# A change to a kernel

A Trainium2 kernel in raw Bass. Each change is traced through the code before it is run; then its result is given, and at the end why.

## The inputs

From the reference program:

~~~python
D_MODEL = 1024
BATCH = 1
SEQ = 1024
DEPTH = 1
D_HEAD = 64
H_SB = 8
H_DSA = 8
H_IDX = 8
D_IDX = 32
SB_W = H_SB * D_HEAD
DSA_W = H_DSA * D_HEAD
IDX_QW = H_IDX * D_IDX
IN_COLS = 3 * SB_W + 3 * DSA_W + IDX_QW + D_IDX + H_IDX + 2 * D_MODEL
D_FF = 4 * D_MODEL
N_META = 16
BLOCK_Q = 128
K_SEL_MAX = 256
ROPE_THETA = 500000.0
RMS_EPS = 1e-6
kernel_name = "hybrid_stickbreak_dsa_gated"
_drawn_inputs = setup_inputs
def setup_inputs(seed: int = 0) -> dict:
    key = jax.random.key(seed)
    ks = jax.random.split(key, 16)
    nrm = lambda k, shape, scale: jax.random.normal(k, shape, jnp.float32) * scale
    return {
        "x": nrm(ks[0], (BATCH, SEQ, D_MODEL), 1.0),
        "meta_tokens": nrm(ks[1], (N_META, D_MODEL), 1.0),
        "w_in": nrm(ks[2], (DEPTH, D_MODEL, IN_COLS), D_MODEL ** -0.5),
        "b_gate": nrm(ks[3], (DEPTH, 2 * D_MODEL), 0.1),
        "w_branch_sb": nrm(ks[4], (DEPTH, SB_W, D_MODEL), SB_W ** -0.5),
        "w_branch_dsa": nrm(ks[5], (DEPTH, DSA_W, D_MODEL), DSA_W ** -0.5),
        "w_out": nrm(ks[6], (DEPTH, D_MODEL, D_MODEL), D_MODEL ** -0.5),
        "g_mix_pre": 1.0 + nrm(ks[7], (DEPTH, D_MODEL), 0.02),
        "g_mix_post": 1.0 + nrm(ks[8], (DEPTH, D_MODEL), 0.02),
        "w_mlp_in": nrm(ks[9], (DEPTH, D_MODEL, D_FF), D_MODEL ** -0.5),
        "w_mlp_out": nrm(ks[10], (DEPTH, D_FF, D_MODEL), D_FF ** -0.5),
        "g_mlp_pre": 1.0 + nrm(ks[11], (DEPTH, D_MODEL), 0.02),
        "g_mlp_post": 1.0 + nrm(ks[12], (DEPTH, D_MODEL), 0.02),
    }
def setup_inputs(seed=0):
    import zlib
    import numpy as np
    out = dict(_drawn_inputs(seed))
    spreads = {}
    factors = {'g_mix_post': 30.502, 'g_mlp_pre': 38.498, 'g_mlp_post': 63.238}
    for name, (base, spread) in spreads.items():
        noise = np.random.default_rng([zlib.crc32(name.encode()), seed]).standard_normal(out[name].shape)
        drawn = base * np.exp(spread * noise) if base else spread * noise
        out[name] = __import__('jax').numpy.asarray(drawn.astype(out[name].dtype))
    for name, factor in factors.items():
        out[name] = (out[name] * factor).astype(out[name].dtype)
    return out
~~~

## The kernel

This version passes the check below. Parts that the changes do not touch are left out, as marked.

~~~python
import itertools
from contextlib import ExitStack
import numpy as np
import concourse.bass as bass
from concourse import mybir
F32, F32R, BF16, I32 = mybir.dt.float32, mybir.dt.float32r, mybir.dt.bfloat16, mybir.dt.int32
ALU, ACT = mybir.AluOpType, mybir.ActivationFunctionType
ds = bass.ds
P = 128
D = 1024
SEQ = 1024
META = 16
T = META + SEQ
KT = D // P
H, DH = 8, 64
# ... lines 16 to 19 left out
NB = SEQ // P
# ... lines 21 to 23 left out
KEYS = [META + P * (i + 1) for i in range(NB)]
# ... lines 25 to 33 left out
UNITS = [("iA", 0), ("iB", 0), ("iC", 0), ("rq", 0), ("rk", 0)]
UNITS += [(kind, p) for p in range(4) for kind in ("k", "q", "v")]
UNITS += [("nq", p) for p in range(3)] + [("nk", p) for p in range(3)]
UNITS += [("v", p) for p in range(4, 8)] + [("g", p) for p in range(2 * KT)]
U_STEP = 11
assert len(UNITS) == U_BRANCH
SB, DS = 0, 1
ROPED = ("iA", "rq", "rk")
THIRDS = [(0, 348), (348, 696), (696, T)]
HALVES = [(META, META + HALF), (META + HALF, T)]
CHUNK = [(u, c0, c1) for u, (kind, p) in enumerate(UNITS) for c0, c1 in (HALVES if kind in ("iB", "rq", "q", "nq", "g") else THIRDS)]
NC_ALL = len(CHUNK)
FIRST_CHUNK = [min(n for n in range(NC_ALL) if CHUNK[n][0] == u) for u in range(U_BRANCH)]
LAST_CHUNK = [max(n for n in range(NC_ALL) if CHUNK[n][0] == u) for u in range(U_BRANCH)]
NC_STEP = FIRST_CHUNK[U_STEP]
ROPE_NO = {n: k for k, n in enumerate(n for n in range(NC_ALL) if UNITS[CHUNK[n][0]][0] in ROPED)}
LO_NO = {n: k for k, n in enumerate(n for n in range(NC_ALL) if UNITS[CHUNK[n][0]][0] not in ("v", "g"))}
CPU = {"iA": LAST_CHUNK[0] + 1}
STORES = []
for n_ in range(NC_ALL):
    kind_ = UNITS[CHUNK[n_][0]][0]
    dmas_ = {"iA": 8, "iC": 4, "v": 1, "g": 1}.get(kind_, 2)
    STORES.append(dmas_ + (STORES[n_ - 2] if n_ >= 2 else 0))
def even_chunks(keys):
    n = -(-keys // HALF)
    step = -(-keys // (2 * n)) * 2
    return [(c * step, min((c + 1) * step, keys)) for c in range(n)]
ZCH = [even_chunks(keys) for keys in KEYS]
CH = [(i, c0, c1) for i in range(1, NB) for c0, c1 in ZCH[i]]
NCH = len(CH)
def groups(i):
    tiles = [(0, META, 0)] + [(c + 1, P, META + c * P) for c in range(i + 1)]
    return [tiles[g:g + 4] for g in range(0, len(tiles), 4)]
BLOCKS = (7, 0, 6, 1, 5, 2, 4, 3)
PAIRS = ((6, 7), (0, 1), (4, 5), (2, 3))
PT_A, PT_B = 17 * P, 9 * P
def pair_of(j):
    t, g, i = JOBS[j]
    return 4 * g + next(n for n, p in enumerate(PAIRS) if i in p)
def pt_at(i, slot):
    if (i, slot) in ((7, 8), (3, 4)):
        return 2 * P * slot
    return 2 * P * slot + P * (i % 2)
def pieces(g):
    h, cuts = 8 * g, []
    for n, (start, halves) in enumerate(((5, 2), (7, 1), (9, 2), (11, 1))):
        e, o = PAIRS[n]
        slots = list(range(o + 2))
        if halves == 2:
            m = (len(slots) + 1) // 2
            cuts += [(h + start, 1, 4 * g + n, slots[:m]), (h + start + 1, 0, 4 * g + n, slots[m:])]
        else:
            cuts += [(h + start, 0, 4 * g + n, slots)]
    return cuts
# ... lines 88 to 93 stand in the diff
PRODUCTS = [[[], []] for _ in range(NJ + 5)]
PRODUCT_END = {}
for g_ in range(2 * H):
    for step_, part_, k_, slots_ in pieces(g_):
        PRODUCTS[step_][part_].append((k_, slots_))
        PRODUCT_END[k_] = step_
OUT_AT = [[k_ for k_, step_ in PRODUCT_END.items() if step_ == j_] for j_ in range(NJ + 6)]
TPN, TP_BANK = {}, []
def tp_take(key, j):
    TPN[key] = len(TP_BANK)
    TP_BANK.append(min((4, 5, 6), key=lambda b: max([n for n, x in enumerate(TP_BANK) if x == b], default=-1)))
for half_ in range(2):
    tp_take(("v", 0, half_), 0)
for j_ in range(NJ + 3):
    if 2 <= j_ < NJ + 2:
        for g_ in range(len(groups(JOBS[j_ - 2][2]))):
            tp_take(("p", j_ - 2, g_), j_)
    if j_ % NB == 4 and j_ // NB + 1 < 2 * H:
        for half_ in range(2):
            tp_take(("v", j_ // NB + 1, half_), j_)
    if j_ in PAIR_AT:
        for half_ in range(2):
            tp_take(("r", PAIR_AT.index(j_), half_), j_)
R_GROUPS = sorted(n_ for key_, n_ in TPN.items() if key_[0] == "r")
SB_GROUPS = sorted(n_ for key_, n_ in TPN.items() if key_[0] == "p" and key_[1] < NJ // 2 and key_[2] < 2)
SB_NO = {n_: k_ for k_, n_ in enumerate(SB_GROUPS)}
HI_NO = [n_ - sum(r_ < n_ for r_ in R_GROUPS + SB_GROUPS) for n_ in range(len(TP_BANK))]
DVE_NO = [n_ - sum(r_ < n_ for r_ in SB_GROUPS) for n_ in range(len(TP_BANK))]
SB_LAST = [SB_NO.get(TPN["p", j_, min(1, len(groups(JOBS[j_][2])) - 1)]) for j_ in range(NJ)]
TP_PREV = [max([m_ for m_ in range(n_) if TP_BANK[m_] == b_], default=None) for n_, b_ in enumerate(TP_BANK)]
W_AT = FIRST_CHUNK[3] + 1
INDEX_AT = [[[] for _ in range(KT)] for _ in range(NC_STEP)]
slots_ = [(n_, k_) for n_ in range(FIRST_CHUNK[4], NC_STEP) for k_ in range(KT)]
for m_ in range(HI * NCH):
    n_, k_ = slots_[m_ * len(slots_) // (HI * NCH)]
    INDEX_AT[n_][k_].append(m_)
def work(j):
    keys = [KEYS[JOBS[x_][2]] if 0 <= x_ < NJ else 0 for x_ in (j, j - 2)]
    return 0.89 * keys[0] + 0.9 * keys[1] + 245 * sum(len(x_[1]) for part_ in PRODUCTS[j] for x_ in part_) + 600
def dve_work(j):
    return 3.5 * KEYS[JOBS[j - 1][2]] + 300 if j >= 1 else 0
STEPS = NJ // 2
left_ = [(n_, k_) for n_ in range(NC_STEP, NC_ALL) for k_ in range(KT)]
cost_ = lambda n: 3 * (CHUNK[n][2] - CHUNK[n][1]) * 0.4435
per_step = (sum(cost_(n_) for n_, _ in left_) + sum(work(j_) for j_ in range(STEPS))) / STEPS
FILL, due_, spent_ = [], 0.0, 0.0
for j_ in range(NJ + 5):
    parts_ = []
    for part_ in range(2):
        if j_ < STEPS:
            due_ += (per_step - work(j_)) / 2
        got_ = []
        while left_ and j_ < STEPS and (spent_ < due_ or (j_ == STEPS - 1 and part_ == 1)):
            got_.append(left_.pop(0))
# ... lines 148 to 153 left out
END_STEP = {CHUNK[n_][0]: j_ for j_ in range(NJ + 5) for part_ in ENDS[j_] for n_ in part_}
END_STEP.update({u_: -1 for u_ in range(U_STEP)})
HEAD_UNITS = [[5 + 3 * (g_ // 2) + k_ for k_ in range(3)] for g_ in range(H)]
HEAD_UNITS += [[3, 4] + list(range(17, 23)) + [23 + g_ // 2] for g_ in range(H)]
# ... lines 158 to 160 left out
SEARCH = [[max(0.0, dve_step - dve_work(j_)) / 2] * 2 if j_ < SEARCH_STEPS else [0.0, 0.0] for j_ in range(NJ + 6)]
# ... lines 162 to 164 left out
LAST_SUM = [max(3, 7, key=o_.index) for o_ in ORDER]
# ... lines 166 to 193 left out
B_STEPS = [(j_, part_) for j_ in range(RELOAD[3] + 6, NJ - 2) for part_ in range(2)]
B_FILL = [[[], []] for _ in range(NJ + 6)]
for n_ in range(4 * PARTS):
    j_, part_ = B_STEPS[n_ * len(B_STEPS) // (4 * PARTS)]
    B_FILL[j_][part_].append(divmod(n_, 4))
B_ENDS = [[[m_ for m_, h_ in part_ if h_ == 3] for part_ in parts_] for parts_ in B_FILL]
B_STARTS = [[m_ for part_ in parts_ for m_, h_ in part_ if h_ == 0] for parts_ in B_FILL]
# ... lines 201 to 219 left out
def build(nc, x, meta, w_units, b_gate, g_pre, g_post, g_mlp_pre, g_mlp_post, ident, strict, fill,
          rope_i, rope_d, out):
    with ExitStack() as ctx:
# ... lines 223 to 230 left out
        q_d, k_d = [scratch(f"q_d{t}", 2, H * DH, SEQ) for t in range(2)], [scratch(f"k_d{t}", 2, H * DH, T) for t in range(2)]
        v_d, iq_d, ik_d = scratch("v_d", 2 * H * DH, T), scratch("iq_d", 2, HI * DI, SEQ), scratch("ik_d", 2, DI, T)
        def head_rows(d, half, g):
            if g < H:
                return d[SB][half, g * DH:(g + 1) * DH, :]
            return d[DS][half].rearrange("(d h) t -> h d t", h=H)[g - H]
        g_d, o_d = scratch("g_d", 2 * D, SEQ), scratch("o_d", H, 2 * DH, SEQ)
# ... lines 238 to 402 left out
        with ExitStack() as st:
# ... lines 404 to 420 left out
            or_in, or_sum, or_hi, or_lo = sem("f_orin"), sem("f_orsum"), sem("f_orhi"), sem("f_orlo")
# ... lines 422 to 436 left out
            def o_part(k):
                return bk[7 if k < 4 * H or k % 2 == 0 else 1][:, 0:2 * P]
# ... lines 439 to 441 left out
            def sum_col(j):
                t, g, i = JOBS[j]
                return 128 + 16 * ((g - H) // 2) + 2 * i + g % 2
            block = st.enter_context(nc.Block())
            @block.sync
            def _(sp):
# ... lines 448 to 487 left out
                                     iq_d[g % 2].rearrange("(d h) t -> h d t", h=HI)[h]).then_inc(qi_in[h], 16)
                def load_head(g):
                    s = g % 2
                    if g >= 2:
                        sp.wait_ge(z_ready, Z_END[8 * (g - 1) - 1])
                        sp.wait_ge(tp_ready, TPN["v", g - 1, 1] + 1)
                    elif g == 1:
                        sp.wait_ge(tp_ready, TPN["v", 0, 1] + 1)
                        sp.wait_ge(s_ready, HI * NCH)
                    for half in range(2):
                        rows = slice(64 * half, 64 * half + 64)
                        sp.dma_start(q_st[s][rows].bitcast(F32), head_rows(q_d, half, g)).then_inc(q_in[s], 16)
                        sp.dma_start(k_hi[s][rows].bitcast(F32), head_rows(k_d, 0, g)).then_inc(q_in[s], 16)
                        sp.dma_start(k_lo[s][rows].bitcast(F32), head_rows(k_d, 1, g)).then_inc(q_in[s], 16)
                    sp.dma_start(v_raw[0:DH, :], v_d[g * DH:(g + 1) * DH, 0:T // 2 + 8]).then_inc(v_in, 16)
                    sp.dma_start(v_raw[DH:P, 0:T // 2 - 8], v_d[g * DH:(g + 1) * DH, T // 2 + 8:T]).then_inc(v_in, 16)
                def spill(k):
                    sp.wait_ge(o_free, k + 1)
                    sp.dma_start(o_d[k // 4, :, pair_cols(k)], o_st[:, k % 2]).then_inc(o_spilled[k % 2], 16)
                sp.dma_start(rp_cos[:], rope_i[0]).then_inc(tab_in, 16)
                sp.dma_start(rp_sin[:], rope_i[1]).then_inc(tab_in, 16)
                for u in range(U_STEP):
                    load_unit(sp, u + 2, u % 2)
                    if u == 1:
                        sp.wait_ge(rope_r, CPU["iA"])
                        sp.dma_start(rp_cos[:], rope_d[0]).then_inc(tab_in, 16)
                        sp.dma_start(rp_sin[:], rope_d[1]).then_inc(tab_in, 16)
                    for n in range(FIRST_CHUNK[u], LAST_CHUNK[u] + 1):
                        if n == FIRST_CHUNK[3]:
                            for v in range(3):
                                in_dram(v)
                            for g in range(4):
                                sp.dma_start(ki[32 * g:32 * g + 32].bitcast(F32), ik_d[g // 2]).then_inc(ki_in, 16)
                            load_qi(0)
                        store(n)
                        if 0 <= n - FIRST_CHUNK[3] < HI - 1:
                            load_qi(n - FIRST_CHUNK[3] + 1)
                    if u == 8:
                        for v in (5, 6, 7):
                            in_dram(v)
                        load_head(0)
                def load_gate(m):
                    u, k, c = part_at(m)
                    sp.dma_start(gate_sb[:, m % 2], g_d[k * P:(k + 1) * P, c * HALF:(c + 1) * HALF]).then_inc(gate_sb_in[m % 2], 16)
                def store_part(m):
                    u, k, c = part_at(m)
                    sp.wait_ge(part_gated, m + 1)
                    sp.dma_start(m1_d[k * P:(k + 1) * P, c * HALF:(c + 1) * HALF], m1_st[:, m % 2]).then_inc(m1_out[m % 2], 16)
                    if m + 2 < PARTS:
                        load_gate(m + 2)
                for j in range(NJ + 5):
                    for u in STARTS[j]:
                        load_unit(sp, u + 2, u % 2)
                    for m in B_STARTS[j]:
# ... lines 542 to 556 stand in the diff
                    if j % NB == 1 and j // NB + 1 < 2 * H:
                        g = j // NB + 1
                        for u in HEAD_UNITS[g]:
# ... lines 560 to 565 stand in the diff
                                sp.wait_ge(o_spilled[s], 16 * 4 * (p + 1))
                            if p == 0:
                                in_dram(U_BRANCH - 1)
                            else:
                                sp.wait_ge(or_lo, p)
                            for half in range(2):
                                for g in range(2):
                                    sp.dma_start(o_raw[half][DH * g:DH * g + DH], o_d[2 * p + g, DH * half:DH * half + DH, :]).then_inc(or_in, 16)
            @block.gpsimd
            def _(pool):
                def rest_chunk(n):
                    u = CHUNK[n][0]
                    if n in LO_NO:
                        b, w = n % 2, CHUNK[n][2] - CHUNK[n][1]
                        pool.wait_ge(hi_evac, n + 1)
                        pool.tensor_tensor(stage_lo[:, b, 0:w], stage_lo[:, b, 0:w].bitcast(F32), stage_hi[:, b, 0:w].bitcast(F32),
                                           ALU.subtract).then_inc(lo_evac, 1)
                    if n == LAST_CHUNK[u]:
                        rest_unit(pool, u + 2, u % 2)
                def rest_turned(j):
                    for k, tiles in enumerate(groups(JOBS[j][2])[:2]):
                        raw = a_buf[:, j % 3, 512 * k:512 * k + len(tiles) * P].rearrange("p (c k) -> p c k", c=len(tiles))
                        pool.wait_ge(sb_hi, SB_NO[TPN["p", j, k]] + 1)
                        pool.tensor_tensor(pt_of(pt_lo, j, tiles), raw, pt_of(pt_hi, j, tiles).bitcast(F32), ALU.subtract).then_inc(sb_lo, 1)
                for u in range(U_STEP):
                    rest_unit(pool, u + 2, u % 2)
                for j in range(STEPS + 2):
                    for n in ENDS[j][0]:
                        rest_chunk(n)
                    if j >= 2:
                        rest_turned(j - 2)
                    for n in ENDS[j][1]:
                        rest_chunk(n)
                for j in range(NJ // 2 + 1, NJ + 6):
                    for p in range(4):
                        if j == RELOAD[p] + 1:
                            pool.wait_ge(or_in, 64 * (p + 1))
                            pool.tensor_tensor(o_raw[0][:], o_raw[0][:], o_raw[1][:], ALU.add).then_inc(or_sum, 1)
                        if j == RELOAD[p] + 3:
                            pool.wait_ge(or_hi, p + 1)
                            pool.tensor_tensor(o_lo[:, p, :], o_raw[0][:], o_hi[:, p, :].bitcast(F32), ALU.subtract).then_inc(or_lo, 1)
                    for p in range(3):
                        if j == PAIR_AT[p]:
                            pool.wait_ge(op_hi, p + 1)
                            pool.tensor_tensor(o_lo[:, 4 + p, :], o_pair[p][:], o_hi[:, 4 + p, :].bitcast(F32), ALU.subtract).then_inc(op_lo, 1)
                    for m in B_ENDS[j][0] + B_ENDS[j][1] if j < NJ + 5 else []:
                        if m % 4 == 3:
                            u = part_at(m)[0]
                            rest_unit(pool, u + 2, u % 2)
            @block.tensor
            def _(pe):
                def bank_read(n):
                    kind = UNITS[CHUNK[n][0]][0]
                    if kind in ("v", "g") or n >= NC_STEP:
# ... lines 620 to 637 left out
                def branch_part(m, h):
                    u, k, c = part_at(m)
                    if h == 0:
                        if m == 0:
                            pe.wait_ge(or_lo, 4)
                            bank_read(NC_ALL - 2 + NC_ALL % 2)
                        else:
                            pe.wait_ge(part_gated, m)
                        pe.wait_ge(lo_done, u + 1)
                    for n, (w, a) in enumerate(((w_hi, o_hi), (w_hi, o_lo), (w_lo, o_hi))):
                        mm = pe.matmul(bk[0][:], w[:, u % 2, 4 * (k % 2) + h, :], a[:, h, c * HALF:(c + 1) * HALF], start=h == 0 and n == 0,
                                       stop=h == 3 and n == 2)
                    if h == 3:
                        mm.then_inc(part_mm, 1)
# ... lines 652 to 697 left out
                def turn(j):
# ... lines 699 to 701 left out
                    else:
                        pe.wait_ge(exp_done, j + 1 - NJ // 2)
                    for k, tiles in enumerate(groups(i)):
                        n = TPN["p", j, k]
                        turn_bank(n)
                        for m, (slot, r, col) in enumerate(tiles):
                            mm = pe.transpose(bk[TP_BANK[n]][0:r, m * P:(m + 1) * P], a_buf[:, j % 3, col:col + r], idf[:])
                        mm.then_inc(tp_ready, 1)
                def turn_sums(p):
                    pe.wait_ge(r_spread, p + 1)
                    for half in range(2):
                        n = TPN["r", p, half]
                        turn_bank(n)
                        for m in range(4):
                            i = 4 * half + m
                            mm = pe.transpose(bk[TP_BANK[n]][:, m * P:(m + 1) * P], r_wide[:, i * P:(i + 1) * P], idf[:])
                        mm.then_inc(tp_ready, 1)
                def product(k, slots):
                    g, (e, o) = k // 4, PAIRS[k % 4]
                    hi, lo = pt_hi[k % 2], pt_lo[k % 2]
                    first, last = slots[0] == 0, slots[-1] == o + 1
                    if first and k == 4 * H + 1:
                        bank_read(NC_ALL - 2 + (1 + NC_ALL) % 2)
                    elif first and k:
                        pe.wait_ge(o_free, k if k <= 4 * H else k - 1)
                    for slot in slots:
                        for i in (e, o):
                            if slot % 4 == 0 and slot < i + 2:
                                n = TPN["p", 8 * g + BLOCKS.index(i), slot // 4]
                                if n in SB_NO:
                                    pe.wait_ge(sb_lo, SB_NO[n] + 1)
                                else:
                                    pe.wait_ge(tp_free, DVE_NO[n] + 1)
                        r = META if slot == 0 else P
                        if slot <= e + 1:
                            dst, cols = o_part(k), slice(2 * P * slot, 2 * P * slot + 2 * P)
                        else:
                            dst, cols = o_part(k)[:, P:2 * P], slice(pt_at(o, slot), pt_at(o, slot) + P)
                        for w in (hi, lo):
                            mm = pe.matmul(dst, v_hl[0:r, g % 2, slot, :], w[0:r, cols], start=slot == 0 and w is hi,
                                           stop=slot == o + 1 and w is lo)
                    if last:
                        mm.then_inc(pv_done, 1)
                for n in range(NC_STEP):
                    for kt in range(KT):
                        project(n, kt)
                        if n == W_AT and kt == 0:
                            pe.wait_ge(hi_evac, LAST_CHUNK[2] + 1)
                            for i in range(NB):
                                mm = pe.transpose(bk[7][:, i * HI:(i + 1) * HI], w_t[:, i * P:(i + 1) * P], idf[0:HI, 0:HI])
                            mm.then_inc(wt_t, 1)
                        for m in INDEX_AT[n][kt]:
                            if m == 0:
                                pe.wait_ge(ki_in, 64)
                            index_score(m)
                pe.wait_ge(s_relu, HI * NCH)
                pe.wait_ge(z_tp, 3)
                values(0)
# ... lines 760 to 771 stand in the diff
                        values(j // NB + 1)
                    if j in PAIR_AT:
# ... lines 774 to 779 stand in the diff
                        product(k, slots)
            def value_parts(g, half, n, part):
                d, m = slice(DH * part, DH * part + DH), 5 - half
                src = bk[TP_BANK[n]][:, 0:m * DH].rearrange("p (c d) -> p c d", c=m)
                return (slice(None), g % 2, slice(5 * half, 5 * half + m), d), src
            @block.scalar
            def _(act):
                def evacuate(n):
                    u, c0, c1 = CHUNK[n]
                    kind, p = UNITS[u]
                    b, w = n % 2, c1 - c0
                    act.wait_ge(pj_done, n + 1)
                    if kind in ROPED:
                        r = ROPE_NO[n]
                        if r:
                            act.wait_ge(rope_r, r)
                        act.copy(rp_swp[0:64, 0:w], pj[b][64:P, 0:w])
                        act.copy(rp_swp[64:P, 0:w], pj[b][0:64, 0:w]).then_inc(swapped, 1)
                    if n >= 2:
                        act.wait_ge(stored[b], 16 * STORES[n - 2])
                    if kind in ROPED:
                        act.wait_ge(rope_r, ROPE_NO[n] + 1)
                        act.copy(stage_hi[:, b, 0:w], rp_t1[:, 0:w]).then_inc(hi_evac, 1)
                    elif kind == "v":
                        act.copy(stage_hi[:, b, 0:w].bitcast(F32), pj[b][:, 0:w]).then_inc(hi_evac, 1)
                    elif kind == "g":
                        act.activation(stage_hi[:, b, 0:w].bitcast(F32), pj[b][:, 0:w], ACT.Sigmoid, bias=bg[:, p:p + 1]).then_inc(hi_evac, 1)
                    else:
                        if kind == "iC":
                            m0 = max(c0, META)
                            act.copy(w_t[:, m0 - META:c1 - META], pj[b][96:96 + HI, m0 - c0:w])
                        if u >= U_STEP:
                            act.copy(stage_lo[:, b, 0:w].bitcast(F32), pj[b][:, 0:w])
                        act.copy(stage_hi[:, b, 0:w], pj[b][:, 0:w]).then_inc(hi_evac, 1)
                    if n == LAST_CHUNK[u]:
                        round_unit(act, u + 2, u % 2, (u + 2) // 2)
                def relu(m):
                    _, c0, c1 = CH[m % NCH]
                    act.wait_ge(s_ready, m + 1)
                    if m >= 4:
                        act.wait_ge(s_acc, m - 3)
                    act.activation(relu_b[:, m % 4, 0:c1 - c0], bk[2 + m % 4][:, 0:c1 - c0], ACT.Relu).then_inc(s_relu, 1)
                def sticks(j):
                    t, g, i = JOBS[j]
                    keys = KEYS[i]
                    for m, (c0, c1) in enumerate(ZCH[i]):
                        z = Z_END[j] - len(ZCH[i]) + m
                        src = bk[2 + z % 2][:, 0:c1 - c0]
                        act.wait_ge(z_ready, z + 1)
                        if m == 0 and j >= 3:
                            act.wait_ge(tp_ready, TPN["p", j - 3, len(groups(JOBS[j - 3][2])) - 1] + 1)
                            act.wait_ge(sb_lo, SB_LAST[j - 3] + 1)
                        act.activation(a_buf[:, j % 3, c0:c1], src, ACT.Sigmoid, scale=DH ** -0.5)
                        if m == 0 and j >= 2:
                            act.wait_ge(a_done, j - 1)
# ... lines 835 to 867 left out
                def output(k):
                    g = k // 4
                    act.wait_ge(pv_done, k + 1)
                    if g < H:
# ... lines 872 to 874 left out
                    else:
                        r = DH * (g % 2)
                        act.copy(o_pair[(g - H) // 2][r:r + DH, pair_cols(k)], o_part(k)[0:DH]).then_inc(top_done, 1)
# ... lines 878 to 900 left out
                for j in range(NJ + 5):
                    if j < NJ and JOBS[j][0] == SB:
# ... lines 903 to 907 left out
                    for m in B_ENDS[j][0]:
                        next_unit(m)
                    if 2 <= j < NJ + 2:
                        round_weights(j - 2)
                    if j % NB == 4 and j // NB + 1 < 2 * H:
                        round_values(j // NB + 1)
                    if j < NJ and JOBS[j][0] == DS:
# ... lines 915 to 917 left out
                    for m in B_ENDS[j][1]:
                        next_unit(m)
                    for p in range(4):
                        if j == RELOAD[p] + 3:
                            reload(p)
                    if j > NJ // 2 and j % 16 == 0:
                        spread((j - NJ // 2) // 16 - 1)
                    for k in OUT_AT[j]:
                        output(k)
                    for p in range(3):
                        if j == PAIR_AT[p]:
                            round_pair(p)
            @block.vector
            def _(dve):
# ... lines 932 to 969 left out
                def select():
# ... lines 971 to 1052 left out
                    for b in range(NB):
                        d0 = SOFF[b] + KEYS[b] - P
                        part = sc[:, d0:d0 + P] if b else mask0[:, KEYS[0] - P:KEYS[0]]
                        op(dve.tensor_tensor(part, part, fill_f[:], ALU.add))
# ... lines 1057 to 1067 left out
                def logits(j):
# ... lines 1069 to 1071 left out
                    if j - 2 < NJ // 2:
                        dve.wait_ge(a_done, j - 1)
                    else:
                        dve.wait_ge(exp_done, j - 1 - NJ // 2)
# ... lines 1076 to 1088 left out
                def scale_pair(p):
                    if p < 3:
                        dve.wait_ge(o_free, 4 * H + 8 * (p + 1))
                    else:
                        dve.wait_ge(or_lo, 4)
                    for half in range(2):
                        n = TPN["r", p, half]
                        src, cols = bk[TP_BANK[n]][:], slice(half * HALF, (half + 1) * HALF)
                        dve.wait_ge(tp_ready, n + 1)
                        if p < 3:
                            dve.tensor_tensor(o_pair[p][:, cols], o_pair[p][:, cols], src, ALU.mult).then_inc(tp_free, 1)
                        else:
                            dve.wait_ge(m1_out[half], 16 * KT)
                            dve.tensor_copy(r_last[:, cols], src).then_inc(tp_free, 1)
                def rest_weights(j):
                    t, g, i = JOBS[j]
                    for k, tiles in enumerate(groups(i)):
                        n, m = TPN["p", j, k], len(tiles)
                        if n in SB_NO:
                            continue
                        dve.wait_ge(tp_hi, HI_NO[n] + 1)
                        dve.tensor_tensor(pt_of(pt_lo, j, tiles), bk[TP_BANK[n]][:, 0:m * P].rearrange("p (c k) -> p c k", c=m), pt_of(pt_hi, j, tiles).bitcast(F32),
                                          ALU.subtract).then_inc(tp_free, 1)
                def rest_values(g):
                    for half in range(2):
                        n = TPN["v", g, half]
                        dve.wait_ge(tp_hi, HI_NO[n] + 1)
                        dst, src = value_parts(g, half, n, 1)
                        dve.tensor_tensor(v_hl[dst], src, v_hl[value_parts(g, half, n, 0)[0]].bitcast(F32), ALU.subtract).then_inc(tp_free, 1)
                def gate_part(m):
                    dve.wait_ge(gate_sb_in[m % 2], 16 * (m // 2 + 1))
                    if m >= 2:
                        dve.wait_ge(m1_out[m % 2], 16 * (m // 2))
                    dve.wait_ge(part_mm, m + 1)
                    dve.tensor_tensor(m1_st[:, m % 2], bk[0][:], gate_sb[:, m % 2], ALU.mult).then_inc(part_gated, 1)
                def add_bottom(k):
                    g, r = k // 4, DH * (k // 4 % 2)
                    dst = o_pair[(g - H) // 2][r:r + DH, pair_cols(k)]
                    dve.wait_ge(top_done, k + 1 - 4 * H)
                    dve.tensor_tensor(dst, dst, o_part(k)[DH:P], ALU.add).then_inc(o_free, 1)
                for n in range(NC_STEP):
                    for kt in range(KT):
                        if n == W_AT and kt == 0:
                            dve.wait_ge(wt_t, 1)
                            dve.tensor_copy(w_tok[:], bk[7][:, 0:NB * HI]).then_inc(wt_done, 1)
                            dve.wait_ge(wt_done, 1)
                        for m in INDEX_AT[n][kt]:
                            accumulate(m)
                    rest(n)
                dve.wait_ge(s_relu, HI * NCH)
                for q in range(3):
                    dve.memset(bk[4 + q][:], 0.0).then_inc(z_tp, 1)
                for q in range(2):
                    dve.memset(n_buf[:, q, T:T + 1], 1.0).then_inc(n_one, 1)
                dve.wait_ge(n_one, 2)
                rest_values(0)
                search, spent, due = select(), 0.0, 0.0
                for j in range(NJ + 6):
                    if 1 <= j < NJ + 1 and JOBS[j - 1][0] == SB:
                        stick(j - 1)
                    if j > NJ // 2 and j % 16 == 0:
                        reciprocals((j - NJ // 2) // 16 - 1)
                    if j < NJ and JOBS[j][0] == DS:
                        logits(j)
# ... lines 1153 to 1160 stand in the diff
                    if 2 <= j < NJ + 2:
                        rest_weights(j - 2)
                    for k in (OUT_AT[j - 1] if j else ()):
                        if k >= 4 * H:
                            add_bottom(k)
                    if j % NB == 4 and j // NB + 1 < 2 * H:
                        rest_values(j // NB + 1)
                    if j in PAIR_AT:
                        scale_pair(PAIR_AT.index(j))
# ... lines 1170 to 1176 stand in the diff
                        spent += next(search, 1e9)
        gate = at("gate", [P, 2, 2, SEQ], F32, O_BACK)
        gated = at("gated", [P, 2, 2, SEQ], F32, O_BACK + 16384)
        m_hi = at("m_hi", [P, KT, SEQ], F32R, O_RB)
        m_lo = at("m_lo", [P, KT, SEQ], F32R, O_RB + KT * SEQ * 4)
        O_TOP = O_RB + 2 * KT * SEQ * 4
        f_d = scratch("f_d", FF // 2, 7, P, HALF)
        raw3 = at("raw3", [P, D], F32, O_TOP)
        raw_ring = [raw3[:]] + [w_raw[:, s].rearrange("p k n -> p (k n)") for s in (U_OUT % 2, (U_OUT + 1) % 2)]
        ring_in = [sem(f"t_raw{r}") for r in range(3)]
        V0 = U_OUT + 2
        def load_ring(sp, v):
            sp.wait_ge(lo_done, v - 2)
            r = (v - V0) % 3
            sp.dma_start(raw_ring[r], w_units[v * P:(v + 1) * P, :]).then_inc(ring_in[r], 16)
        def wide(name, off):
            return at(name, [P, D], F32R, off)
        row_hi = [w_hi[:, (U_OUT + k) % 2].rearrange("p k n -> p (k n)") for k in range(2)]
        row_lo = [w_lo[:, (U_OUT + k) % 2].rearrange("p k n -> p (k n)") for k in range(2)]
        row_hi += [wide(f"row_hi{k}", O_XA + (k - 2) * 8192)[:] for k in range(2, KT)]
        row_lo += [wide(f"row_lo{k}", O_XA + (k - 2) * 8192 + 4096)[:] for k in range(2, KT)]
        O_SLOTS, O_MH, O_ML = O_XA + 49152, O_RB, O_RB + KT * SEQ * 4
        HT = KT // 2
        gb = at("gb", [P, 2, D], F32, O_SEL)
        rr, nn = at("rr", [P, 2, D], F32, O_BACK), at("nn", [P, 2, D], F32, O_BACK + 8192)
        t2_raw, t3_raw = (at(n, [P, HT, HALF], F32, O_BACK + 16384 + 8192 * i) for i, n in enumerate(("t2_raw", "t3_raw")))
        m_raw = at("m_raw", [P, KT, SEQ], F32, O_ML)
        t_hi = [at(f"t_hi{i}", [P, HT, HALF], F32R, O_XA + 16384 * i) for i in range(3)]
        t_lo = [at(f"t_lo{i}", [P, HT, HALF], F32R, O_XA + 16384 * i + 8192) for i in range(3)]
        junk_m = at("junk_m", [P, D], F32, O_SLOTS + 12288)
        slot_at = [O_SLOTS, O_SLOTS + 4096, O_SLOTS + 8192, O_W + 8192, O_W + 12288, O_SLOTS + 12288]
        s_hi = [at(f"s_hi{r}", [P, HT, P], F32R, o) for r, o in enumerate(slot_at)]
        s_lo = [at(f"s_lo{r}", [P, HT, P], F32R, o + 2048) for r, o in enumerate(slot_at)]
        unit_at = [O_W, O_W + 4096, O_TOP, O_TOP + 4096, O_BACK + 4096, O_BACK + 8192]
        u_raw = [at(f"u_raw{r}", [P, KT, P], F32, o) for r, o in enumerate(unit_at)]
        s13 = [at(f"s13_{x}", [P, HT, P], F32, O_W + 20480 + 2048 * x) for x in range(2)]
        s24 = [at(f"s24_{x}", [P, HT, P], F32, O_SEL + 4096 + 2048 * x) for x in range(2)]
        def pair_of_tiles(name, off):
            return [at(f"{name}{x}", [P, HALF], F32, off + 2048 * x) for x in range(2)]
        c11, c22 = pair_of_tiles("c11_", O_W + 16384), pair_of_tiles("c22_", O_SEL)
        c12, c21 = pair_of_tiles("c12_", O_BACK), pair_of_tiles("c21_", O_BACK + 20480)
        f_s1, f_s2 = pair_of_tiles("f_s1_", O_BACK + 12288), pair_of_tiles("f_s2_", O_BACK + 24576)
        f_s3, f_s4 = pair_of_tiles("f_s3_", O_BACK + 28672), pair_of_tiles("f_s4_", O_BACK + 16384)
        QP = 4
        f_raw = [at(f"f_raw{r}", [P, QP, HALF], F32, O_ML + 16384 * r) for r in range(2)]
        f_hi = [at(f"f_hi{r}", [P, QP, HALF], F32R, O_XA + 16384 * r) for r in range(2)]
        f_lo = [at(f"f_lo{r}", [P, QP, HALF], F32R, O_XA + 16384 * r + 8192) for r in range(2)]
        v_hi = [at(f"v_hi{r}", [P, QP, HALF], F32R, O_MH + 16384 * r) for r in range(2)]
        v_lo = [at(f"v_lo{r}", [P, QP, HALF], F32R, O_MH + 16384 * r + 8192) for r in range(2)]
        b_raw = {n: at(f"b{n}", [P, QP, HALF], F32, o) for n, o in ((11, O_ML + 8192), (12, O_W), (22, O_TOP), (21, O_BACK + 16384))}
        t13 = at("t13", [P, QP, HALF], F32, O_ML + 24576)
        t24 = at("t24", [P, QP, HALF], F32, O_SEL)
        acc = at("acc", [P, NB, D], F32, O_XA + 32768)
        fin = {4 + n: at(f"fin{n}", [P, D], F32, (O_ML + 8192 + 4096 * n) if n < 2 else O_W + 4096 * (n - 2)) for n in range(4)}
# ... lines 1231 to 1233 left out
        with ExitStack() as st:
# ... lines 1235 to 1248 left out
            w_sum, s_hi_done, s_lo_done, product, copied, added = (sem("m_" + n) for n in ("wsum", "shi", "slo", "prod", "copy", "add"))
# ... lines 1250 to 1280 left out
            def _(sp):
# ... lines 1282 to 1327 left out
                def load_b(n, c):
                    row = (U_MLP + FF + 8 * c) * P
                    part = w_units[row:row + 8 * P, :].rearrange("(q two p) n -> two p q n", two=2, p=P)[n // 10 - 1]
                    sp.dma_start(b_raw[n][:], part[:, :, (n % 10 - 1) * HALF:(n % 10) * HALF]).then_inc(b_in[n], 16)
# ... lines 1332 to 1339 left out
                for g in range(GROUPS):
# ... lines 1341 to 1357 left out
                    else:
                        sp.wait_ge(product, USE[5, b] + 1)
# ... lines 1360 to 1373 left out
                    if g + 1 == GROUPS:
                        sp.wait_ge(product, USE[3, b] + 1)
# ... lines 1376 to 1386 left out
                sp.wait_ge(product, N1)
# ... lines 1388 to 1456 left out
            def _(pe):
# ... lines 1458 to 1495 left out
                def inner(k):
# ... lines 1497 to 1538 left out
                    mm.then_inc(product, 1)
# ... lines 1540 to 1581 left out
            def _(act):
# ... lines 1583 to 1586 left out
                def round_first(k):
# ... lines 1588 to 1593 left out
                    if k >= RING:
                        act.wait_ge(product, k - RING + 1)
# ... lines 1596 to 1598 left out
                def round_second(i, h):
# ... lines 1600 to 1602 left out
                    else:
                        act.wait_ge(product, USE[3 if i else 5, FF // 2 - 1] + 1)
# ... lines 1605 to 1683 left out
                def inner_out(k):
                    p, j = FIRST[k]
                    g, x = j // 2, j % 2
                    act.wait_ge(product, k + 1)
# ... lines 1688 to 1749 left out
            def _(dve):
# ... lines 1751 to 1868 left out
                def inner_add(k):
# ... lines 1870 to 1872 left out
                    dve.wait_ge(product, k + 1)
# ... lines 1874 to 1903 left out
                def t_sums(i):
# ... lines 1905 to 1915 left out
                    if free in SECOND:
                        dve.wait_ge(vl, 2 * (SECOND.index(free) + 1))
                    elif p == 5:
                        dve.wait_ge(product, USE[3, FF // 2 - 1] + 1)
# ... lines 1920 to 2011 left out
def kernel(x, meta_tokens, w_in, b_gate, w_branch_sb, w_branch_dsa, w_out, g_mix_pre, g_mix_post,
# ... lines 2013 to 2032 left out
    units += [cols([(H * d + h, c + DH * h + d) for h in range(H) for d in range(16)]) for c in (1536, 2048)]
    for p in range(4):
        units += [unit(w_in, c + P * p) for c in (512, 0, 1024)]
    units += [cols([(H * d + h, c + DH * h + 16 + 16 * n + d) for h in range(H) for d in range(16)]) for c in (1536, 2048) for n in range(3)]
# ... lines 2037 to 2051 left out
    freq_d = np.repeat(np.arange(8), H)
# ... lines 2053 to 2068 left out
~~~

## The check

Each version is built for the chip and then run in the instruction-level simulator with its race detector on. The run must end, and the outputs must be finite and agree with the reference within bounds. A version can fail by a data race, a semaphore race, a deadlock, NaN or inf, wrong values, a read of memory that it has not written, or a refusal by the build. The simulator fills memory that was never written with NaN and refuses most reads of bytes that still belong to an earlier tile.

## Change 1, to the kernel above

~~~diff
--- before.py
+++ after.py
@@ -88,6 +88,7 @@
 JOBS = [(t, H * t + h, i) for t in (SB, DS) for h in range(H) for i in BLOCKS]
 NJ = len(JOBS)
 Z_END = list(itertools.accumulate(len(ZCH[i]) for _, _, i in JOBS))
+SECOND_HALF = NJ // 2 + 2
 NZ_SB = Z_END[NJ // 2 - 1]
 RELOAD = [NJ // 2 + 6 + 4 * p_ for p_ in range(4)]
 PAIR_AT = [NJ // 2 + 16 * (p_ + 1) + 4 for p_ in range(3)] + [NJ + 1]
@@ -542,15 +543,9 @@
                         if m % 4 == 0:
                             u = part_at(m)[0]
                             load_unit(sp, u + 2, u % 2)
-                    if j == RELOAD[3] + 4:
-                        sp.wait_ge(or_lo, 4)
-                        load_gate(0)
-                        load_gate(1)
                     for part in range(2):
                         for n in ENDS[j][part]:
                             store(n)
-                        for m in B_ENDS[j][part]:
-                            store_part(m)
                     for k in OUT_AT[j]:
                         if k < 4 * H:
                             spill(k)
@@ -560,6 +555,12 @@
                             assert END_STEP[u] < j, (u, END_STEP[u], j)
                             in_dram(u)
                         load_head(g)
+                    for m in B_ENDS[j - 1][0] + B_ENDS[j - 1][1] if j else []:
+                        store_part(m)
+                    if j == RELOAD[3] + 4:
+                        sp.wait_ge(or_lo, 4)
+                        load_gate(0)
+                        load_gate(1)
                     for p in range(4):
                         if j == RELOAD[p]:
                             for s in range(2):
@@ -760,12 +761,11 @@
                 for j in range(NJ + 5):
                     if j < NJ:
                         scores(j)
-                    for k, slots in PRODUCTS[j][0]:
-                        product(k, slots)
+                    if j < SECOND_HALF:
+                        for k, slots in PRODUCTS[j][0]:
+                            product(k, slots)
                     for n, kt in FILL[j][0]:
                         project(n, kt)
-                    for m, h in B_FILL[j][0]:
-                        branch_part(m, h)
                     if 2 <= j < NJ + 2:
                         turn(j - 2)
                     if j % NB == 4 and j // NB + 1 < 2 * H:
@@ -774,6 +774,11 @@
                         turn_sums(PAIR_AT.index(j))
                     for n, kt in FILL[j][1]:
                         project(n, kt)
+                    for m, h in B_FILL[j][0]:
+                        branch_part(m, h)
+                    if j >= SECOND_HALF:
+                        for k, slots in PRODUCTS[j][0]:
+                            product(k, slots)
                     for m, h in B_FILL[j][1]:
                         branch_part(m, h)
                     for k, slots in PRODUCTS[j][1]:
@@ -1153,8 +1158,6 @@
                     if j < NJ + 5:
                         for n in ENDS[j][0]:
                             rest(n)
-                        for m in B_ENDS[j][0]:
-                            gate_part(m)
                     due += SEARCH[j][0]
                     while spent < due:
                         spent += next(search, 1e9)
@@ -1170,7 +1173,7 @@
                     if j < NJ + 5:
                         for n in ENDS[j][1]:
                             rest(n)
-                        for m in B_ENDS[j][1]:
+                        for m in B_ENDS[j][0] + B_ENDS[j][1]:
                             gate_part(m)
                     due += SEARCH[j][1]
                     while spent < due:
~~~

### Trace

1. Hunks in order.
   - `SECOND_HALF = NJ // 2 + 2` is a new constant.
   - Sync: `load_gate(0)`, `load_gate(1)` and `store_part` move below `load_head`. `store_part` now takes parts that ended in step j-1 (`gate_sb`, `m1_st`, `gate_sb_in`, `m1_out`, `part_gated`).
   - Tensor: for j >= `SECOND_HALF`, the `PRODUCTS[j][0]` products go behind the turn, values and sums (banks 7 and 1, `pt_hi`, `pt_lo`, `pv_done`). `B_FILL[j][0]` also goes there (bank 0, `part_mm`).
   - Vector: `gate_part` for `B_ENDS[j][0]` moves to the end of the step.

2. Constants. NJ = 2·8·8 = 128, so `SECOND_HALF` = 66. `RELOAD` = [70, 74, 78, 82] and `PAIR_AT` = [84, 100, 116, 129]. `B_STEPS` runs j = 88..125, giving 76 slots. `scale_pair(3)` awaits `m1_out[half]` at 16·8, so PARTS = 16 and there are 64 items. Part m ends at slot floor((4m+3)·76/64): 3, 8, 13, 17, 22, 27, 32, 36, 41, 46, 51, 55, 60, 65, 70, 74. The ends in part 0 are m=1 (step 92), 4 (99), 6 (104), 7 (106), 9 (111), 12 (118), 14 (123) and 15 (125).

3. Which products move? `pieces` puts part 0 pieces at 8g+6, 8g+7, 8g+10 and 8g+11, so at j%8 = 6, 7, 2, 3. Values come at j%8 = 4 and sums at 84, 100, 116 (4 mod 8) and 129 (1 mod 8). A moved product therefore never shares a step with values or sums; only `turn(j-2)` and branch parts stand in front.

4. Can the turn wait for something behind the moved product? At j%8 = 2 the turned job is block 7: 9 tiles, three groups. `tp_take` picks the least recently used of banks 4, 5, 6, so the three take distinct banks whose earlier tiles were turned before this step. At j%8 = 6 block 5 needs two groups; at 7 and 3 blocks 2 and 0 need one. Those frees come from `rest_weights` of earlier steps. No same-step free is needed, so the turn completes and the product follows.

5. Buffer reuse. Pair 0 ends at 8g+6 in `pt_hi[0]`. Job 8g+4, of pair 2 in the same buffer, is turned at 8g+6. Previously the product stood before that turn; now it stands after. Does the scalar queue wait for `pv_done` before overwriting `pt_hi`? `round_weights` is left out. If it waits explicitly, the product needs only its own pair's tiles, turned at 8g+2 and 8g+4, so no circle forms. If it leaned only on `tp_ready`, the old order would have protected it and the new one would not. The vector write to `pt_lo` follows the scalar through `tp_hi`. The printed lines do not decide this; it stays the largest risk.

6. First moved case, step 66. Product 30 ends there, behind `turn(64)`, which awaits `exp_done` 1. That comes from job 64, whose scores are already issued. Product 31 at step 67 awaits `o_free` 31, from `output(30)` at the end of scalar step 66. Scalar step 66 needs turn(64) and product 30, both issued in tensor step 66. This closes.

7. Later output waits. Product k > 33 awaits `o_free` k-1. For k = 4g+1 at 8g+7, product k-2 ended at 8g+3 and `add_bottom` runs at vector step 8g+4. For k = 4g+3 at 8g+11, k-2 ended at 8g+7. Both frees lie in earlier steps. Product 33 at step 71 is past every FILL chunk, all of which end before step 64, so `bank_read` is satisfiable.

8. `v_hl[g%2]`: the last product of head g-1 ends at 8g+3, and values for head g+1 are turned at 8g+4. That product is still issued before those transposes. The Trainium skill's tensor page says matmuls start and complete in program order, so the values' `tp_ready` still covers it.

9. Branch parts behind the turn: does scalar `next_unit(m)`, which precedes `round_weights(j-2)`, close a circle? The danger is a step where values reuse a bank of the same step: j%8 = 4 has two turned groups plus two value groups on three banks. The unit-changing parts by the `m % 4 == 3` tests in Pool are 3, 7, 11, 15, at steps 96 (part 1), 106 (part 0), 115 (part 1), 125 (part 0). Steps 106 and 125 are 2 and 5 mod 8, without values; their turns take 3 and 1 groups with banks freed by earlier steps. Part 7's last matmuls are reached even while scalar holds at `next_unit(7)`. Parts 1 and 6 end at 92 and 104: 92 is 4 mod 8, but 1%4 is not 3; `next_unit` is left out, though its Pool counterpart does nothing there.

10. Gate order. `branch_part(2, 0)` is item 8, slot 9, step 92 part 1, and awaits `part_gated` 2. `gate_part(1)` now ends vector step 92, behind `rest_weights(90)`, `add_bottom` and `rest_values`. Those need the turn and values of step 92, both issued before the branch part, and products of step 91 or earlier. No circle. A part 0 start has its predecessor gated in an earlier step. At step 100 `scale_pair(1)` needs sums also turned before the branch parts.

11. Bank 0: `start` only at h == 0 and n == 0, and every next part awaits `part_gated`, so the vector read of bank 0 stays ordered before the rewrite. Products in banks 7 and 1 interleave in other banks.

12. Sync, first trips. Step 86 awaits `or_lo` 4 (Pool step 85), then loads gates 0 and 1; 86%8 is 6, so no head stands before them. Part 0 ends at step 89; its store is at step 90, followed by `load_gate(2)`. `gate_part(2)` runs at step 94 (slot 13) and awaits `gate_sb_in[0]` 32 and `m1_out[0]` 16, both issued at 90.

13. Sync, middle and last. Step 97 runs `load_head(13)` before `store_part(3)`; the head awaits scores of job 95 and values of head 12, both earlier. The next user, `gate_part(5)`, is at step 101. Part 15 ends at 125 and is stored at 126; the loop reaches 132, so all 16 are stored, eight per parity, before step 129 needs 128. `if j` guards index -1. `load_gate(m+2)` still follows `part_gated` m+1, so buffer and semaphore counts stay separated.

14. Weighing. No printed cycle, lost store or changed count was found. The riskiest access is the scalar write to `pt_hi[k%2]` against the later-placed product; it would be closed by a `pv_done` wait in the omitted `round_weights`. Were that wait implicit, a data race would come first. The forecast is a pass.

Verdict before the run: it passes the check (chance of passing: 77 in 100).

### Result

The version passed the check. It also gave the right result on a Trainium2 chip.

## Why change 1 passed

A near version deadlocked:

~~~text
DeadlockException: Deadlock detected!
simulate(): machine quiescent with 32 timeline(s) still parked — deadlock:
  core 0 I-10099: parked on SemWait { wait: SyncWait { sync_type: semaphore, id: 164, ant_name: Some("f_tp"), wait_mode: sem_ge_imm, wait_value: Some(188), wait_reg: None }, receive_overhead_ns: 8 }
  core 0 I-12050: parked on SemWait { wait: SyncWait { sync_type: semaphore, id: 183, ant_name: Some("f_pmm"), wait_mode: sem_ge_imm, wait_value: Some(2), wait_reg: None }, receive_overhead_ns: 7 }
[cut]
~~~

From that version to this one:

~~~diff
--- before.py
+++ after.py
@@ -1159,6 +1159,4 @@
                         for n in ENDS[j][0]:
                             rest(n)
-                        for m in B_ENDS[j][0]:
-                            gate_part(m)
                     due += SEARCH[j][0]
                     while spent < due:
@@ -1169,13 +1167,12 @@
                         if k >= 4 * H:
                             add_bottom(k)
-                    late = 0
-                    if (j - late) % NB == 4 and (j - late) // NB + 1 < 2 * H:
-                        rest_values((j - late) // NB + 1)
-                    if j - late in PAIR_AT:
-                        scale_pair(PAIR_AT.index(j - late))
+                    if j % NB == 4 and j // NB + 1 < 2 * H:
+                        rest_values(j // NB + 1)
+                    if j in PAIR_AT:
+                        scale_pair(PAIR_AT.index(j))
                     if j < NJ + 5:
                         for n in ENDS[j][1]:
                             rest(n)
-                        for m in B_ENDS[j][1]:
+                        for m in B_ENDS[j][0] + B_ENDS[j][1]:
                             gate_part(m)
                     due += SEARCH[j][1]
~~~

It could most easily have broken at step 92. `branch_part` for `B_FILL[j][0]` now stands behind `turn(90)` and `values(12)` on the tensor queue. Those take four transpose groups, numbers 184 to 187, on three banks (4, 5, 6), so group 187 reuses the bank of group 184. That bank is freed only by `rest_weights(90)` on the vector queue.

The near version still ran `gate_part(m)` for `B_ENDS[j][0]` before `rest_weights(j - 2)`. Its `gate_part(1)` waits `dve.wait_ge(part_mm, m + 1)`, the printed "f_pmm" >= 2. The cycle is: vector waits for part 1, part 1 stands behind group 187, and group 187 waits for the bank held by the vector's later `rest_weights(90)`. The "f_tp" >= 188 wait fits a reader of group 187, `TPN["v", 12, 1] + 1`, likely the scalar's value rounding. The tensor engine's own parked wait is in the cut part.

Here `for m in B_ENDS[j][0] + B_ENDS[j][1]:` follows `rest_weights`, `rest_values` and `scale_pair`, so the bank is freed first. The rule comes from the code: a queue must not wait for work placed behind something that its own later instructions release. The message confirms it.

The trace in hindsight. The forecast was right. Step 10 decided it: `gate_part(1)` "now ends vector step 92, behind `rest_weights(90)`, `add_bottom` and `rest_values`". Step 9 had named the pressure point, two turned groups plus two value groups on three banks. Recounted, the part ends, group counts and semaphore values hold. One sentence of step 4 is false: "Those frees come from `rest_weights` of earlier steps". At j%8 = 6, except step 126, the two groups of block 5 reuse the banks of the two value groups turned at j%8 = 4, which `rest_values` frees (after a step in `PAIR_AT`, the banks of the sums, which `scale_pair` frees). Those frees also lie in an earlier step, so its conclusion stands.

Step 5 rested on the left-out `round_weights`, and step 9 partly on the left-out `next_unit`. The passing run shows that the simulator's race detector found no race on `pt_hi` and that no circle formed through `next_unit`. The chip run gave the right result, which does not by itself show how `pt_hi` is guarded.

To carry over. When matmuls on the tensor queue move behind transposes that reuse a bank within the same step, check that the engine freeing that bank does not wait for those matmuls before its freeing instruction.
